# A change to a kernel

A Trainium2 kernel in raw Bass. Each change is traced through the code before it is run; then its result is given, and at the end why.

## The inputs

From the reference program:

~~~python
D_MODEL = 2048
BATCH = 1
SEQ = 256
DEPTH = 1
HEAD_DIM = 128
N_HEAD_SLOTS = 8
DILATED_GROUPS = ((128, 1), (512, 4), (2048, 16))
N_GROUPS = len(DILATED_GROUPS)
ATTN_WIDTH = N_HEAD_SLOTS * HEAD_DIM
POOL_WINDOWS = (2, 4, 8, 16)
N_POOL_GROUPS = len(POOL_WINDOWS)
POOL_WIDTH = D_MODEL // 2
POOL_GROUP = POOL_WIDTH // N_POOL_GROUPS
N_BRANCHES = 2
SPLIT_SIZES = (N_GROUPS * ATTN_WIDTH,
               N_GROUPS * ATTN_WIDTH,
               N_GROUPS * ATTN_WIDTH,
               ATTN_WIDTH,
               POOL_WIDTH,
               POOL_WIDTH,
               N_BRANCHES * D_MODEL)
IN_WIDTH = sum(SPLIT_SIZES)
DEEPNORM_ALPHA = (2.0 * DEPTH) ** 0.25
DEEPNORM_BETA = (8.0 * DEPTH) ** -0.25
LN_EPS = 1e-5
NEG_INF = -1e30
kernel_name = "hybrid_dilated_attn_pool_gated_deepnorm"
_drawn_inputs = setup_inputs
def setup_inputs(seed: int = 0) -> dict:
    key = jax.random.key(seed)
    ks = jax.random.split(key, 11)
    f32 = jnp.float32
    x = jax.random.normal(ks[0], (BATCH, SEQ, D_MODEL), f32)
    w_in = jax.random.normal(ks[1], (DEPTH, D_MODEL, IN_WIDTH), f32) * D_MODEL ** -0.5
    b_gate = jax.random.normal(ks[2], (DEPTH, N_BRANCHES * D_MODEL), f32) * 0.02
    w_pool = jax.random.normal(ks[3], (DEPTH, N_POOL_GROUPS, POOL_GROUP, POOL_GROUP), f32) * POOL_GROUP ** -0.5
    pool_scale = 1.0 + 0.02 * jax.random.normal(ks[4], (DEPTH, POOL_WIDTH), f32)
    w_proj_attn = jax.random.normal(ks[5], (DEPTH, ATTN_WIDTH, D_MODEL), f32) * ATTN_WIDTH ** -0.5 * DEEPNORM_BETA
    w_proj_pool = jax.random.normal(ks[6], (DEPTH, POOL_WIDTH, D_MODEL), f32) * POOL_WIDTH ** -0.5 * DEEPNORM_BETA
    w_out = jax.random.normal(ks[7], (DEPTH, D_MODEL, D_MODEL), f32) * D_MODEL ** -0.5 * DEEPNORM_BETA
    ln_gamma = 1.0 + 0.02 * jax.random.normal(ks[8], (DEPTH, D_MODEL), f32)
    ln_beta = 0.02 * jax.random.normal(ks[9], (DEPTH, D_MODEL), f32)
    return {"x": x, "w_in": w_in, "b_gate": b_gate, "w_pool": w_pool, "pool_scale": pool_scale,
            "w_proj_attn": w_proj_attn, "w_proj_pool": w_proj_pool, "w_out": w_out,
            "ln_gamma": ln_gamma, "ln_beta": ln_beta}
def setup_inputs(seed=0):
    import zlib
    import numpy as np
    out = dict(_drawn_inputs(seed))
    spreads = {}
    factors = {'b_gate': 8.0,
     'pool_scale': 8.0,
     'w_proj_attn': 3.109,
     'ln_gamma': 2.862,
     'ln_beta': 2.783}
    for name, (base, spread) in spreads.items():
        noise = np.random.default_rng([zlib.crc32(name.encode()), seed]).standard_normal(out[name].shape)
        drawn = base * np.exp(spread * noise) if base else spread * noise
        out[name] = __import__('jax').numpy.asarray(drawn.astype(out[name].dtype))
    for name, factor in factors.items():
        out[name] = (out[name] * factor).astype(out[name].dtype)
    return out
~~~

## The kernel

This version passes the check below. Parts that the changes do not touch are left out, as marked.

~~~python
from contextlib import ExitStack
import numpy as np
import concourse.bass as bass
from concourse import mybir
F32 = mybir.dt.float32
F32R = mybir.dt.float32r
ALU = mybir.AluOpType
ACT = mybir.ActivationFunctionType
P = 128
SEQ = 256
D_MODEL = 2048
HEADS = 8
HEAD_DIM = 128
DILATED = ((128, 1), (512, 4), (2048, 16))
GROUPS = len(DILATED)
POOL_WINDOWS = (2, 4, 8, 16)
POOL_GROUP = 256
POOL_WIDTH = D_MODEL // 2
POOL_TILES = POOL_WIDTH // P
POOL_STEPS = 4
POOL_COEFS = POOL_STEPS + 1
LN_EPS = 1e-5
ALPHA = 2.0 ** 0.25
SCALE = HEAD_DIM ** -0.5
NEG_INF = -1e30
TT = SEQ // P
KT = D_MODEL // P
OT = D_MODEL // P
HALF = KT // 2
CHUNK = KT * P
RING = 3
AHEAD = 2
WARM_UP = 10
PIECES = tuple((k, k + 2) for k in range(0, KT, 2))
ABREAST = RING
SIDE_BY_SIDE = 5
APART = (ABREAST - 1, ABREAST)
PIECE_COLS = SEQ + ABREAST * P
A_STEPS, A_CHUNKS = HEADS, 12
B_STEPS, B_CHUNKS = 4, 12
A_BANKED = A_CHUNKS - GROUPS
POOL_MAP = A_STEPS * A_CHUNKS
B_FIRST = POOL_MAP + 1
C_FIRST = B_FIRST + B_STEPS * B_CHUNKS
CHUNKS = C_FIRST + OT
BLOCK = 512
ROWS = 5
BLOCKS = D_MODEL // BLOCK
BLOCK_CHUNKS = OT // BLOCKS
BLOCK_KT = KT // BLOCK_CHUNKS
FROM = 1
V_FIRST, Z_ATTN, U_POOL, Z_POOL = 6, 9, 10, 11
SCORES_AFTER, SOFTMAX_SUM, PT_AFTER, PT_SPLIT = 6, 7, 8, 9
assert V_FIRST % RING == 0 and GROUPS == RING
KEYS = SEQ + (GROUPS - 1) * P
PT_BANKS = 2
PAD = 16
assert all(dilation % TT == 0 for _, dilation in DILATED[1:])
TOKENS = np.arange(SEQ).reshape(P, TT).T.reshape(-1)
def banked(n, j):
    if n == 0:
        return j - min(max(j - V_FIRST, 0), GROUPS)
    return A_STEPS * A_BANKED + n - B_FIRST + j
def banked_per(n):
    return A_BANKED if n == 0 else B_CHUNKS
def layer_kernel(nc, first_d, x_d, stream_d, bias_d, scale_d, gamma_d, rows_d, row_kind_d, ident_d, mask_d,
                 coef_d, inv_d, beta_d, out_d):
    with ExitStack() as ctx:
        def sem(name):
            return ctx.enter_context(nc.semaphore(name))
        def psum(name, shape):
            return ctx.enter_context(nc.psum_tensor(name, shape, F32))
        arena = ctx.enter_context(nc.sbuf_tensor("arena", [P, 206 * 256], F32))
        del arena
        base = nc.sbuf_base - 206 * 1024
        base = (base + 31) // 32 * 32
        def place(at, items):
            made = []
            for name, shape, dt in items:
                made.append(nc.alloc_sbuf_tensor_at(name, [P] + shape, dt, offset=at))
                at += 4 * int(np.prod(shape))
            return at, made
        at, (xt, w_raw, w_hi, w_lo, ident, coef, gate_bias, half_bias, pool_scale,
             nmax, smax, den, rden, stats, mv, rstd, shift_parts, shift,
             row_kind) = place(base, [
                 ("xt", [KT, 2, SEQ], F32R),
                 ("w_raw", [RING, CHUNK], F32), ("w_hi", [RING, CHUNK], F32R),
                 ("w_lo", [RING, CHUNK], F32R), ("ident", [P], F32),
                 ("coef", [POOL_TILES * POOL_COEFS], F32), ("gate_bias", [2 * OT], F32),
                 ("half_bias", [2 * OT], F32), ("pool_scale", [POOL_TILES], F32),
                 ("nmax", [8], F32), ("smax", [8], F32), ("den", [8], F32), ("rden", [8], F32),
                 ("stats", [TT, 2 * BLOCKS, 6], F32), ("mv", [TT, 8], F32), ("rstd", [8], F32),
                 ("shift_parts", [TT, 8], F32), ("shift", [8], F32),
                 ("row_kind", [8], F32)])
        at_ya = at
        at, (ya,) = place(at_ya, [("ya", [HEADS, 2, SEQ], F32R)])
        at_p = at
        at, (p_hi, p_lo) = place(at_p, [("p_hi", [POOL_TILES, SEQ], F32R),
                                        ("p_lo", [POOL_TILES, SEQ], F32R)])
        at_szp = at
        at, (szp, corr, gate_f, th_gate, gate, mixed_f, sum_f) = place(at, [
            ("szp", [POOL_TILES, SEQ], F32), ("corr", [2, SEQ], F32), ("gate_f", [2, SEQ], F32),
            ("th_gate", [2, SEQ], F32), ("gate", [2, SEQ], F32), ("mixed_f", [SEQ], F32),
            ("sum_f", [SEQ], F32)])
        at_phase = at
        end_a, (q_hi, q_lo, keys, v_hi, v_lo, mask, s_sb, pt, mixed_corr, silu_za,
                qk_f, u_pad, pool_a, pool_b, inv) = place(at_phase, [
                    ("q_hi", [GROUPS, SEQ], F32R), ("q_lo", [GROUPS, SEQ], F32R),
                    ("keys", [GROUPS, 2, SEQ], F32R),
                    ("v_hi", [TT, GROUPS * P], F32R),
                    ("v_lo", [TT, GROUPS * P], F32R), ("mask", [TT, KEYS], F32),
                    ("s_sb", [TT, KEYS], F32), ("pt", [PT_BANKS, 2, 512], F32R),
                    ("mixed_corr", [SEQ], F32), ("silu_za", [SEQ], F32),
                    ("qk_f", [2, SEQ], F32), ("u_pad", [PAD + SEQ], F32), ("pool_a", [PAD + SEQ], F32),
                    ("pool_b", [PAD + SEQ], F32), ("inv", [POOL_TILES, PAD], F32)])
        _, (first_raw,) = place(at_ya + 2048, [("first_raw", [KT * PIECE_COLS], F32)])
        assert at_ya + 2048 + KT * PIECE_COLS * 4 <= at_phase
        _, (zeros,) = place(at_ya, [("zeros", [512], F32R)])
        end_b, (yp, merged) = place(at_phase, [
            ("yp", [POOL_TILES, 2, SEQ], F32R), ("merged", [OT, 2, SEQ], F32R)])
        _, (yp_f,) = place(end_b - 2 * 2 * SEQ * 4, [("yp_f", [2, 2 * SEQ], F32)])
        _, (res,) = place(at_p, [("res", [TT, D_MODEL], F32)])
        _, (gamma, rows) = place(at_ya, [("gamma", [D_MODEL], F32), ("rows", [D_MODEL], F32)])
        _, (rows_hi, rows_signed) = place(at_phase, [
            ("rows_hi", [D_MODEL], F32), ("rows_signed", [D_MODEL], F32)])
        _, (shift_rows, row_parts) = place(at_szp, [
            ("shift_rows", [TT, P], F32R), ("row_parts", [D_MODEL], F32R)])
        _, (last_hi, last_lo, beta, shifted) = place(base, [
            ("last_hi", [CHUNK], F32R), ("last_lo", [CHUNK], F32R), ("beta", [D_MODEL], F32),
            ("shifted", [2, BLOCK], F32)])
        _, (corr_pair, pair_f) = place(at_szp, [("corr_pair", [2, SEQ], F32), ("pair_f", [2, SEQ], F32)])
        assert max(end_a, end_b) <= nc.sbuf_usable_end, (end_a, end_b, nc.sbuf_usable_end)
        proj_ps = psum("proj_ps", [P, 2, 512])
        attn_ps = psum("attn_ps", [P, 4 * 512])
        value_ps = psum("value_ps", [P, 512])
        mixed_ps = psum("mixed_ps", [P, 512])
        v_ps = (attn_ps[:, 1536:1536 + GROUPS * P], value_ps[:, 0:GROUPS * P])
        proj_pair = attn_ps[:, 0:1024].rearrange("p (b c) -> p b c", b=2)
        def block_sum(c, t):
            return (value_ps, mixed_ps)[t] if c % 2 == 0 else attn_ps[:, (2 + t) * 512:(3 + t) * 512]
        HALF_BLOCK = BLOCK // 2
        def last_sum(h):
            return attn_ps[:, 3 * 512:3 * 512 + HALF_BLOCK] if h == 0 else mixed_ps[:, 0:HALF_BLOCK]
        def norm_shift(c):
            return attn_ps[:, c * 512:(c + 1) * 512] if c < 2 else proj_ps[:, c - 2, :]
# ... lines 146 to 155 left out
        lo_split = sem("lo_split")
        chunk_done = sem("chunk_done")
# ... lines 158 to 160 left out
        bias_ready = sem("bias_ready")
# ... lines 162 to 173 left out
        mixed_free = sem("mixed_free")
        y_split = sem("y_split")
        pool_split = sem("pool_split")
        pool_ready = sem("pool_ready")
        yp_f_ready = sem("yp_f_ready")
        yp_hi_done = sem("yp_hi_done")
# ... lines 180 to 194 left out
        N_CONSTS = 6
        CONSTS = 16 * N_CONSTS
        block = ctx.enter_context(nc.Block())
        def piece_cols(q):
            return slice(PIECES[q][0] * P, PIECES[q][1] * P)
        def piece_raw(q):
            return first_raw[:, PIECES[q][0] * PIECE_COLS:PIECES[q][1] * PIECE_COLS]
        def piece_x(q):
            before, upto = PIECES[q]
            return piece_raw(q)[:, 0:(upto - before) * SEQ].rearrange("p (k s) -> p k s", s=SEQ)
        def piece_w(q):
            before, upto = PIECES[q]
            return piece_raw(q)[:, (upto - before) * SEQ:(upto - before) * PIECE_COLS].rearrange(
                "p (n c) -> p n c", n=ABREAST)
        def parts_of(q):
            return [slice(n, n + 1) for n in range(ABREAST)] if q == 0 else [slice(0, ABREAST)]
        def parts_done(n, q):
            return n + 1 if q == 0 else ABREAST + q
        def apart(j):
            return attn_ps[:, (j - APART[0]) * 512:(j - APART[0] + 1) * 512]
        def landed(eng, n, j, i, per):
            eng.wait_ge(raw_landed[(n + j) % RING], 16 * ((n + j) // RING) + i * (16 * per // RING))
        @block.sync
        def _(sp):
            def load(slot, chunk):
                sp.dma_start(w_raw[:, slot, :], stream_d[chunk, :, :]).then_inc(raw_landed[slot], 16)
            for q, (before, upto) in enumerate(PIECES):
                lies = slice(P * before * PIECE_COLS, P * upto * PIECE_COLS)
# ... lines 223 to 229 left out
            with sp.Fori(1, whole) as i:
                for j in range(RING):
                    sp.wait_ge(lo_split, i * (2 * RING) + 2 * (j + 1))
                    sp.dma_start(w_raw[:, j, :],
                                 stream_d[bass.ds(i * RING + (RING + j), 1), :, :]
                                 .rearrange("a p n -> (a p) n")).then_inc(raw_landed[j], 16)
            for n in range(RING * (whole + 1), CHUNKS):
                sp.wait_ge(lo_split, 2 * (n - RING + 1))
                load(n % RING, n)
            for n in range(TT * BLOCKS):
# ... lines 240 to 244 left out
        def _(pe):
            mm, turn = nc.tensor.matmul, nc.tensor.transpose
            ring_hi = w_hi[:, :, :].rearrange("p r c -> p (r c)")
            ring_lo = w_lo[:, :, :].rearrange("p r c -> p (r c)")
            def product(out, a_hi, a_lo, b_hi, b_lo, first=True, last=True):
                mm(out, a_hi, b_hi, start=first, stop=False)
                mm(out, a_hi, b_lo, start=False, stop=False)
                return mm(out, a_lo, b_hi, start=False, stop=last)
            def k_tile(bank, tile, slot, k, first, last):
                cols = slice(k * P, (k + 1) * P)
                mm(bank, w_hi[:, slot, cols], tile.rearrange("p a s -> p (a s)"), start=first, stop=False)
                return mm(bank[:, SEQ:2 * SEQ], w_lo[:, slot, cols], tile[:, 0, :], start=False, stop=last)
            def chunk(n, j, i, per, moving):
                slot = (n + j) % RING
                for half in range(2):
                    pe.wait_ge(lo_split, 2 * (n + j) + half + 1 + i * (2 * per))
                    for k in range(half * HALF, (half + 1) * HALF):
                        bank, tile, first, last = moving(k)
                        done = k_tile(bank, tile, slot, k, first, last)
                done.then_inc(chunk_done, 1)
            def next_bank(n, j, i):
                pe.wait_ge(proj_free, FROM + banked(n, j) + i * banked_per(n))
            def from_x(bank):
                return lambda k: (proj_ps[:, bank, :], xt[:, k, :, :], k == 0, k == KT - 1)
            def first_bank(n):
                return apart(n) if n in APART else proj_ps[:, n, :]
            def first_part(n, q):
                pe.wait_ge(x_lo_done, q + 1)
                pe.wait_ge(piece_lo_done, parts_done(n, q))
                for k in range(*PIECES[q]):
                    done = k_tile(first_bank(n), xt[:, k, :, :], n, k, k == 0, k == KT - 1)
                return done
            def first_chunks():
                for q in range(SIDE_BY_SIDE):
                    for n in range(ABREAST):
                        first_part(n, q)
                for n in range(ABREAST):
                    for q in range(SIDE_BY_SIDE, len(PIECES)):
                        done = first_part(n, q)
                    done.then_inc(chunk_done, 1)
            def scores(i):
                pe.wait_ge(qk_split, i * (2 * GROUPS) + 2 * GROUPS)
                pe.wait_ge(pt_split, FROM + i * PT_BANKS)
                for t in range(TT):
                    q = slice(t * P, (t + 1) * P)
                    out = attn_ps[:, t * 512:(t + 1) * 512].rearrange("p (a c) -> p a c", a=2)
                    for g in range(1, GROUPS):
                        cols = slice((g - 1) * P, g * P)
                        mm(out[:, :, cols], q_hi[:, g, q], keys[:, g, :, q], start=True, stop=False)
                        mm(out[:, 1, cols], q_lo[:, g, q], keys[:, g, 0, q], start=False, stop=True)
                for t in range(TT):
                    q = slice(t * P, (t + 1) * P)
                    done = product(attn_ps[:, 1024 + t * SEQ:1024 + (t + 1) * SEQ], q_hi[:, 0, q], q_lo[:, 0, q],
                                   keys[:, 0, 0, :], keys[:, 0, 1, :])
                done.then_inc(scores_ready, 1)
            def turn_probs(i):
                pe.wait_ge(consts_landed, CONSTS)
                pe.wait_ge(probs_ready, i * 2 + 2)
                for kt in range(TT):
                    for t in range(TT):
                        done = turn(attn_ps[:, kt * SEQ + t * P:kt * SEQ + (t + 1) * P],
                                    s_sb[:, t, kt * P:(kt + 1) * P], ident[:, :])
                done.then_inc(pt_ready, 1)
                for g in range(1, GROUPS):
                    for t in range(TT):
                        done = turn(attn_ps[:, g * SEQ + SEQ + t * P:g * SEQ + SEQ + (t + 1) * P],
                                    s_sb[:, t, (g + 1) * P:(g + 2) * P], ident[:, :])
                done.then_inc(pt_ready, 1)
            def values(j, i):
                n = V_FIRST + j
                pe.wait_ge(lo_split, 2 * n + 2 + i * (2 * A_CHUNKS))
                if j == 0:
                    pe.wait_ge(v_split, FROM + i * TT)
                before, upto = j * KT // GROUPS, (j + 1) * KT // GROUPS
                for k in range(before, upto):
# ... lines 320 to 324 left out
                    if j > 0 and k == before:
                        done.then_inc(chunk_done, 1)
                if j == GROUPS - 1:
                    done.then_inc(chunk_done, 1)
            def mix(i):
                pe.wait_ge(pt_split, FROM + i * PT_BANKS + PT_BANKS)
                pe.wait_ge(v_split, FROM + i * TT + TT)
                pe.wait_ge(mixed_free, FROM + i)
                out = mixed_ps[:, :].rearrange("p (a q) -> p a q", a=2)
                tiles = [(0, 0)] + [(g, kt) for g in range(1, GROUPS) for kt in range(TT)] + [(0, 1)]
                for g, kt in tiles:
                    v = slice(g * P, (g + 1) * P)
                    if g == 0:
                        queries, bank, cols = slice(0, SEQ), 0, slice(kt * SEQ, (kt + 1) * SEQ)
                    else:
                        queries, bank = slice(kt * P, (kt + 1) * P), 1
                        cols = slice((g - 1) * SEQ + kt * P, (g - 1) * SEQ + (kt + 1) * P)
                    mm(out[:, :, queries], v_hi[:, kt, v], pt[:, bank, :, cols],
                       start=(g, kt) == tiles[0], stop=False)
                    done = mm(out[:, 1, queries], v_lo[:, kt, v], pt[:, bank, 0, cols],
                              start=False, stop=(g, kt) == tiles[-1])
                done.then_inc(mixed_ready, 1)
            pe.wait_ge(zeros_ready, 1)
            for _ in range(WARM_UP):
                mm(mixed_ps[:, :], zeros[:, 0:P], zeros[:, :], start=True, stop=True)
            pe.sem_inc(chunk_done, FROM)
            def head(i, first):
                for j in range(A_CHUNKS):
                    if first and j < ABREAST:
                        if j == 0:
                            first_chunks()
                    elif V_FIRST <= j < V_FIRST + GROUPS:
                        values(j - V_FIRST, i)
                    elif first and j in APART:
                        chunk(0, j, i, A_CHUNKS, lambda k: (apart(ABREAST), xt[:, k, :, :], k == 0, k == KT - 1))
                    else:
                        chunk(0, j, i, A_CHUNKS, from_x(j % 2))
                    if not (first and j < ABREAST):
                        next_bank(0, j, i)
                    if j == SCORES_AFTER:
                        scores(i)
                    if j == PT_AFTER:
                        turn_probs(i)
                mix(i)
            head(0, True)
            with pe.Fori(1, A_STEPS) as i:
                head(i, False)
            pe.wait_ge(lo_split, 2 * POOL_MAP + 2)
            pe.wait_ge(pool_split, POOL_TILES)
            slot = POOL_MAP % RING
            for g in range(POOL_TILES // 2):
                for m in range(2):
                    for kk in range(2):
                        cols = slice((g * 2 + kk) * POOL_GROUP + m * P, (g * 2 + kk) * POOL_GROUP + (m + 1) * P)
                        last = product(attn_ps[:, g * 512 + m * SEQ:g * 512 + (m + 1) * SEQ],
                                       w_hi[:, slot, cols], w_lo[:, slot, cols],
                                       p_hi[:, 2 * g + kk, :], p_lo[:, 2 * g + kk, :],
                                       first=(kk == 0), last=(kk == 1))
                last.then_inc(pool_ready if g < POOL_TILES // 2 - 1 else chunk_done, 1)
            next_bank(B_FIRST, 0, 0)
            def from_y(k):
                bank, kk = k // HALF, k % HALF
                return (attn_ps[:, bank * 512:(bank + 1) * 512], (ya, yp)[bank][:, kk, :, :],
                        kk == 0, kk == HALF - 1)
            with pe.Fori(0, B_STEPS) as i:
                for j in range(B_CHUNKS):
                    bank = (B_FIRST + j) % 2
                    if j % 3 < 2:
                        chunk(B_FIRST, j, i, B_CHUNKS, from_x(bank))
                    else:
                        pe.wait_ge(y_split, HEADS)
                        pe.wait_ge(yp_split, POOL_TILES // 2)
                        chunk(B_FIRST, j, i, B_CHUNKS, from_y)
                    next_bank(B_FIRST, j, i)
            def out_weights(n, part):
                return (last_hi, last_lo)[part][:, :] if n == CHUNKS - 1 else (w_hi, w_lo)[part][:, n % RING, :]
            def out_products(n, kk, t):
                c, k = (n - C_FIRST) // BLOCK_CHUNKS, (n - C_FIRST) % BLOCK_CHUNKS * BLOCK_KT + kk
                cols, tokens = slice(kk * BLOCK, (kk + 1) * BLOCK), slice(t * P, (t + 1) * P)
                if k == 0 and c >= 2:
                    pe.wait_ge(rows_added, TT * (c - 2) + t + 1)
                return product(block_sum(c, t)[:, :], merged[:, k, 0, tokens], merged[:, k, 1, tokens],
                               out_weights(n, 0)[:, cols], out_weights(n, 1)[:, cols], k == 0, k == KT - 1)
            pe.wait_ge(merged_split, OT - 1)
            for n in range(C_FIRST, CHUNKS - BLOCK_CHUNKS):
                if n == C_FIRST + BLOCK_CHUNKS - 1:
                    pe.wait_ge(merged_split, OT)
                for kk in range(BLOCK_KT):
                    if kk % 2 == 0:
                        pe.wait_ge(lo_split, 2 * n + kk // 2 + 1)
                    for t in range(TT):
                        done = out_products(n, kk, t)
                done.then_inc(chunk_done, 1)
            for n in range(CHUNKS - BLOCK_CHUNKS, CHUNKS):
                for kk in range(BLOCK_KT):
                    if kk % 2 == 0:
                        pe.wait_ge(lo_split, 2 * n + kk // 2 + 1)
                    done = out_products(n, kk, 0)
            done.then_inc(first_rows_done, 1)
# ... lines 424 to 435 left out
            for c in range(1, BLOCKS):
                mm(norm_shift(c)[:, :], shift_rows[0:ROWS, 1, :], row_parts[0:ROWS, c * BLOCK:(c + 1) * BLOCK],
                   start=True, stop=True).then_inc(norm_shift_ready, 1)
        @block.scalar
        def _(act):
            activation = nc.scalar.activation
            def hi_part(slot, half):
                cols = slice(half * HALF * P, (half + 1) * HALF * P)
                activation(w_hi[:, slot, cols], w_raw[:, slot, cols], ACT.Copy).then_inc(hi_split, 1)
            def split_hi(n, j, i, per):
                landed(act, n, j, i, per)
                if n or j >= RING or per:
                    act.wait_ge(chunk_done, FROM + n + j - AHEAD + i * per)
                for half in range(2):
                    hi_part((n + j) % RING, half)
            def correction(n, j, i, per, pair=False, own_bank=False):
                act.wait_ge(chunk_done, FROM + n + j + 1 + i * per)
                if pair:
                    act.wait_ge(proj_free, FROM + banked(n, j) - 2 + i * banked_per(n))
                    activation(corr_pair[:, :, :], proj_pair[:, :, SEQ:2 * SEQ], ACT.Copy).then_inc(act_evac, 1)
                else:
                    b = (n + j) % 2
                    source = (apart(j) if own_bank else proj_ps[:, b, :])[:, SEQ:2 * SEQ]
                    activation(corr[:, b, :], source, ACT.Copy).then_inc(act_evac, 1)
                act.wait_ge(proj_free, FROM + banked(n, j) + i * banked_per(n))
            for q, (before, upto) in enumerate(PIECES):
                act.wait_ge(piece_landed[q], 16)
                activation(xt[:, before:upto, 0, :], piece_x(q), ACT.Copy).then_inc(x_hi_done, 1)
                for n in parts_of(q):
                    activation(w_hi[:, n, piece_cols(q)], piece_w(q)[:, n, :], ACT.Copy).then_inc(piece_hi_done, 1)
            act.sem_inc(hi_split, 2 * ABREAST)
            def exp_probs(i):
                act.wait_ge(max_ready, i + 1)
                for t in range(TT):
                    activation(s_sb[:, t, :], s_sb[:, t, :], ACT.Exp, bias=nmax[:, t:t + 1], scale=SCALE,
                               accum_out=den[:, t:t + 1]).then_inc(exp_done, 1)
            def v_hi_parts(i):
                act.wait_ge(chunk_done, FROM + V_FIRST + GROUPS + i * A_CHUNKS)
                for t in range(TT):
                    activation(v_hi[:, t, :], v_ps[t][:, :], ACT.Copy).then_inc(v_hi_done, 1)
            def head(i, first):
                for j in range(A_CHUNKS):
                    if j == SOFTMAX_SUM:
                        exp_probs(i)
                    if j == PT_SPLIT:
                        for b in range(PT_BANKS):
                            act.wait_ge(pt_ready, i * PT_BANKS + b + 1)
                            activation(pt[:, b, 0, :], attn_ps[:, b * 512:(b + 1) * 512],
                                       ACT.Copy).then_inc(pt_hi_done, 1)
                    if not first or j > 0:
                        split_hi(0, j + AHEAD, i, A_CHUNKS)
                    if j == V_FIRST + GROUPS - 1:
                        v_hi_parts(i)
                    if j == Z_ATTN:
                        act.wait_ge(proj_free, FROM + banked(0, j) + i * A_BANKED)
                    if not V_FIRST <= j < V_FIRST + GROUPS:
                        correction(0, j, i, A_CHUNKS, own_bank=first and j in APART)
                    if j in (Z_ATTN, Z_POOL):
                        act.wait_ge(proj_free, FROM + banked(0, j) + 1 + i * A_BANKED)
                        z = int(j == Z_POOL)
                        activation(th_gate[:, z, :], gate_f[:, z, :], ACT.Tanh, scale=0.5).then_inc(tanh_done, 1)
                act.wait_ge(mixed_ready, i + 1)
                activation(mixed_corr[:, :], mixed_ps[:, SEQ:2 * SEQ], ACT.Copy).then_inc(mixed_corr_done, 1)
            head(0, True)
            with act.Fori(1, A_STEPS) as i:
                head(i, False)
            split_hi(POOL_MAP, AHEAD, 0, 0)
            act.wait_ge(chunk_done, FROM + POOL_MAP + 1)
            act.dma_start(res[:, :, :], x_d).then_inc(tail_landed, 16)
            for g in range(POOL_TILES // 2):
                act.wait_ge(yp_f_ready, g + 1)
                activation(yp[:, 2 * g:2 * g + 2, 0, :],
                           yp_f[:, g % 2, :].rearrange("p (m s) -> p m s", m=2), ACT.Copy).then_inc(yp_hi_done, 1)
            act.wait_ge(bias_ready, 1)
            with act.Fori(0, B_STEPS) as i:
                for j in range(B_CHUNKS):
                    split_hi(B_FIRST, j + AHEAD, i, B_CHUNKS)
                    correction(B_FIRST, j, i, B_CHUNKS, pair=j % 3 == 2)
                    if j % 3 < 2:
                        act.wait_ge(proj_free, FROM + banked(B_FIRST, j) + 1 + i * B_CHUNKS)
                        activation(th_gate[:, j % 3, :], gate_f[:, j % 3, :], ACT.Tanh,
                                   bias=half_bias[:, bass.ds(i * 4 + ((j % 3) * OT + j // 3), 1)],
                                   scale=0.5).then_inc(tanh_done, 1)
            act.wait_ge(chunk_done, FROM + C_FIRST)
            act.dma_start(gamma[:, :], gamma_d).then_inc(tail_landed, 16)
            act.dma_start(beta[:, :], beta_d).then_inc(tail_landed, 16)
            act.dma_start(rows[0:ROWS, :], rows_d).then_inc(tail_landed, 16)
            act.dma_start(row_kind[0:ROWS, 0:2], row_kind_d).then_inc(tail_landed, 16)
            whole = (OT - AHEAD) // RING
            with act.Fori(0, whole) as i:
                for j in range(RING):
                    split_hi(C_FIRST, j + AHEAD, i, RING)
            for e in range(whole * RING + AHEAD, OT - 1):
                split_hi(C_FIRST, e, 0, 0)
            landed(act, CHUNKS - 1, 0, 0, 0)
            for half in range(2):
                cols = slice(half * HALF * P, (half + 1) * HALF * P)
                activation(last_hi[:, cols], w_raw[:, (CHUNKS - 1) % RING, cols], ACT.Copy).then_inc(hi_split, 1)
            activation(rstd[:, 4:5], ident[:, 0:1], ACT.Sqrt)
            for t in range(TT):
                act.wait_ge(var_ready, t + 1)
                activation(rstd[:, t:t + 1], mv[:, t, 2:3], ACT.Sqrt).then_inc(std_ready, 1)
            act.wait_ge(row_turned, 1)
            activation(shift_rows[0:ROWS, 1, :], value_ps[0:ROWS, 0:P], ACT.Copy).then_inc(shift_rows_ready, 1)
        @block.vector
        def _(dve):
            tt, ts = nc.vector.tensor_tensor, nc.vector.tensor_scalar
            stt, copy = nc.vector.scalar_tensor_tensor, nc.vector.tensor_copy
            class Chain:
                count, per, i = 0, 0, 0
                def ready(self):
                    dve.wait_ge(vec, self.count + (self.i * self.per if self.per else 0))
                def add(self, ins):
                    ins.then_inc(vec, 1)
                    self.count += 1
                def link(self, ins):
                    self.add(ins)
                    self.ready()
            chain = Chain()
            for counted in (proj_free, pt_split, v_split, mixed_free):
                dve.sem_inc(counted, FROM)
            def lo_part(slot, half):
                cols = slice(half * HALF * P, (half + 1) * HALF * P)
                tt(w_lo[:, slot, cols], w_raw[:, slot, cols], w_hi[:, slot, cols].bitcast(F32),
                   ALU.subtract).then_inc(lo_split, 1)
            def split_lo(n, j, i, per):
                slot = (n + j) % RING
                for half in range(2):
                    dve.wait_ge(hi_split, 2 * (n + j) + half + 1 + i * (2 * per))
                    lo_part(slot, half)
            def halves_summed(dst, n, j, i, own_bank=False):
                dve.wait_ge(act_evac, banked(n, j) + 1 + i * banked_per(n))
                source = (apart(j) if own_bank else proj_ps[:, (n + j) % 2, :])[:, 0:SEQ]
                tt(dst, source, corr[:, (n + j) % 2, :], ALU.add).then_inc(proj_free, 1)
            def freed(n, j, i):
                dve.wait_ge(proj_free, FROM + banked(n, j) + 1 + i * banked_per(n))
            nc.vector.memset(zeros[:, :].bitcast(F32), 0.0).then_inc(zeros_ready, 1)
            for q, (before, upto) in enumerate(PIECES):
# ... lines 574 to 576 left out
                for n in parts_of(q):
                    dve.wait_ge(piece_hi_done, parts_done(n.stop - 1 if q == 0 else 0, q))
                    tt(w_lo[:, n, piece_cols(q)], piece_w(q)[:, n, :],
                       w_hi[:, n, piece_cols(q)].bitcast(F32), ALU.subtract).then_inc(piece_lo_done, 1)
            dve.sem_inc(lo_split, 2 * ABREAST)
            for pad in (u_pad, pool_a, pool_b):
                chain.add(nc.vector.memset(pad[:, 0:PAD], 0.0))
            chain.ready()
            def sigmoid(z, count, i, per):
                dve.wait_ge(tanh_done, count + i * per)
                chain.link(ts(gate[:, z, :], th_gate[:, z, :], 0.5, 0.5, ALU.mult, ALU.add))
            def masked_max(i):
# ... lines 589 to 604 left out
                chain.link(tt(smax[:, 0:TT], smax[:, 0:TT], smax[:, TT:2 * TT], ALU.max))
                ts(nmax[:, 0:2], smax[:, 0:2], -SCALE, None, ALU.mult).then_inc(max_ready, 1)
            def normalise(i):
                dve.wait_ge(exp_done, i * 2 + 2)
                chain.link(nc.vector.reciprocal(rden[:, 0:2], den[:, 0:2]))
                for t in range(TT):
                    ts(s_sb[:, t, :], s_sb[:, t, :], rden[:, t:t + 1], None, ALU.mult).then_inc(probs_ready, 1)
            def pool(h):
                src = u_pad
# ... lines 614 to 625 left out
                chain.link(copy(hi, in_halves(sum_f[:, :])))
                tt(lo, in_halves(sum_f[:, :]), hi.bitcast(F32), ALU.subtract).then_inc(pool_split, 1)
            def in_halves(row):
                return row.rearrange("p (n a) -> p a n", a=TT)
            def tile_of(t, tile):
                return t[:, bass.ds(tile, 1), :].rearrange("p a s -> p (a s)")
            def split(src, parts, tile, signal):
                both = parts[:, bass.ds(tile, 1), :, :].rearrange("p a b s -> p (a b) s")
                chain.link(copy(both[:, 0, :], src))
                tt(both[:, 1, :], src, both[:, 0, :].bitcast(F32), ALU.subtract).then_inc(signal, 1)
            per_a = 28
            start_a = chain.count
            def head(i, first):
                for j in range(A_CHUNKS):
                    if j == SOFTMAX_SUM:
                        normalise(i)
                    if j == PT_SPLIT:
                        for b in range(PT_BANKS):
                            dve.wait_ge(pt_hi_done, i * PT_BANKS + b + 1)
                            tt(pt[:, b, 1, :], attn_ps[:, b * 512:(b + 1) * 512],
                               pt[:, b, 0, :].bitcast(F32), ALU.subtract).then_inc(pt_split, 1)
                    if j == Z_POOL:
                        freed(0, U_POOL, i)
                        pool(i)
                    if not first or j > 0:
                        split_lo(0, j + AHEAD, i, A_CHUNKS)
                    if j < V_FIRST:
                        g = j // 2
                        hi, lo = ((q_hi[:, g, :], q_lo[:, g, :]), (keys[:, g, 0, :], keys[:, g, 1, :]))[j % 2]
                        halves_summed(qk_f[:, j % 2, :], 0, j, i, own_bank=first and j in APART)
                        freed(0, j, i)
                        chain.link(copy(hi, qk_f[:, j % 2, :]))
                        tt(lo, qk_f[:, j % 2, :], hi.bitcast(F32),
                           ALU.subtract).then_inc(qk_split, 1)
                    if j == SCORES_AFTER:
                        masked_max(i)
                    if j == Z_ATTN:
                        halves_summed(gate_f[:, 0, :], 0, j, i)
                        sigmoid(0, 1, i, 2)
                        chain.add(tt(silu_za[:, :], gate_f[:, 0, :], gate[:, 0, :], ALU.mult))
                    if j == V_FIRST + GROUPS - 1:
                        for t in range(TT):
                            dve.wait_ge(v_hi_done, i * TT + t + 1)
                            tt(v_lo[:, t, :], v_ps[t][:, :], v_hi[:, t, :].bitcast(F32),
                               ALU.subtract).then_inc(v_split, 1)
                    if j == U_POOL:
                        dve.wait_ge(act_evac, banked(0, j) + 1 + i * banked_per(0))
                        main, rest = (row.rearrange("p (a n) -> p a n", a=TT)
                                      for row in (proj_ps[:, j % 2, 0:SEQ], corr[:, j % 2, :]))
                        tt(in_halves(u_pad[:, PAD:PAD + SEQ]), main, rest, ALU.add).then_inc(proj_free, 1)
                    if j == Z_POOL:
                        halves_summed(gate_f[:, 1, :], 0, j, i)
                        sigmoid(1, 2, i, 2)
                        chain.add(stt(out=tile_of(szp, i), in0=gate_f[:, 1, :],
                                      scalar=pool_scale[:, bass.ds(i, 1)], in1=gate[:, 1, :],
                                      op0=ALU.mult, op1=ALU.mult))
                dve.wait_ge(mixed_corr_done, i + 1)
                tt(mixed_f[:, :], mixed_ps[:, 0:SEQ], mixed_corr[:, :], ALU.add).then_inc(mixed_free, 1)
                dve.wait_ge(mixed_free, FROM + i + 1)
                chain.link(tt(mixed_f[:, :], mixed_f[:, :], silu_za[:, :], ALU.mult))
                split(mixed_f[:, :], ya, i, y_split)
            head(0, True)
            assert chain.count - start_a == per_a, chain.count - start_a
            chain.count, chain.per = start_a, per_a
            with dve.Fori(1, A_STEPS) as i:
                chain.i = i
                head(i, False)
            assert chain.count - start_a == per_a, chain.count - start_a
            chain.count, chain.per = start_a + per_a * A_STEPS, 0
            split_lo(POOL_MAP, AHEAD, 0, 0)
            ts(half_bias[:, :], gate_bias[:, :], 0.5, None, ALU.mult).then_inc(bias_ready, 1)
            for g in range(POOL_TILES // 2):
                if g < POOL_TILES // 2 - 1:
                    dve.wait_ge(pool_ready, g + 1)
                else:
                    dve.wait_ge(chunk_done, FROM + POOL_MAP + 1)
                if g >= 2:
                    dve.wait_ge(yp_split, g - 1)
                tt(yp_f[:, g % 2, :], attn_ps[:, g * 512:(g + 1) * 512],
                   szp[:, 2 * g:2 * g + 2, :].rearrange("p a s -> p (a s)"), ALU.mult).then_inc(yp_f_ready, 1)
                if g % 2 == 1:
                    for b in (g - 1, g):
                        dve.wait_ge(yp_hi_done, b + 1)
                        tt(yp[:, 2 * b:2 * b + 2, 1, :], yp_f[:, b % 2, :].rearrange("p (m s) -> p m s", m=2),
                           yp[:, 2 * b:2 * b + 2, 0, :].bitcast(F32), ALU.subtract).then_inc(yp_split, 1)
            per_b = 4 * 5
            start_b = chain.count
            with dve.Fori(0, B_STEPS) as i:
                chain.i, chain.per = i, per_b
                for j in range(B_CHUNKS):
                    split_lo(B_FIRST, j + AHEAD, i, B_CHUNKS)
                    tanhs = 2 * A_STEPS + j // 3 * 2
                    if j % 3 < 2:
                        if j % 3 == 1:
                            sigmoid(0, tanhs + 1, i, 2 * B_STEPS)
                        halves_summed(gate_f[:, j % 3, :], B_FIRST, j, i)
                    else:
                        sigmoid(1, tanhs + 2, i, 2 * B_STEPS)
                        dve.wait_ge(act_evac, banked(B_FIRST, j) + 1 + i * B_CHUNKS)
                        tt(pair_f[:, :, :], proj_pair[:, :, 0:SEQ], corr_pair[:, :, :],
                           ALU.add).then_inc(proj_free, 1)
                        freed(B_FIRST, j, i)
                        chain.link(tt(pair_f[:, :, :], pair_f[:, :, :], gate[:, :, :], ALU.mult))
                        chain.link(tt(sum_f[:, :], pair_f[:, 0, :], pair_f[:, 1, :], ALU.add))
                        split(sum_f[:, :], merged, i * 4 + j // 3, merged_split)
            assert chain.count - start_b == per_b, chain.count - start_b
            chain.count, chain.per = start_b + per_b * B_STEPS, 0
            def add_rows(c, t):
                at = res[:, t, c * BLOCK:(c + 1) * BLOCK]
                stt(out=at, in0=at, scalar=ALPHA, in1=block_sum(c, t)[:, :],
                    op0=ALU.mult, op1=ALU.add).then_inc(rows_added, 1)
            def statistics(c, t):
                dve.wait_ge(rows_added, TT * c + t + 1)
                chain.add(nc.vector.bn_stats(stats[:, t, c, :], res[:, t, c * BLOCK:(c + 1) * BLOCK]))
            def times_gamma(c, t):
                at = res[:, t, c * BLOCK:(c + 1) * BLOCK]
                chain.add(tt(at, at, gamma[:, c * BLOCK:(c + 1) * BLOCK], ALU.mult))
            def last_half(h):
                cols = slice((BLOCKS - 1) * BLOCK + h * HALF_BLOCK, (BLOCKS - 1) * BLOCK + (h + 1) * HALF_BLOCK)
                at = res[:, 1, cols]
                dve.wait_ge(last_rows_done, h + 1)
                stt(out=at, in0=at, scalar=ALPHA, in1=last_sum(h), op0=ALU.mult, op1=ALU.add).then_inc(rows_added, 1)
                dve.wait_ge(rows_added, TT * (BLOCKS - 1) + 1 + h + 1)
                chain.add(nc.vector.bn_stats(stats[:, 1, BLOCKS - 1 + h, :], at))
                if h == 1:
                    variance(1)
                chain.ready()
                chain.add(tt(at, at, gamma[:, cols], ALU.mult))
            def variance(t):
                chain.ready()
                chain.link(nc.vector.bn_aggr(mv[:, t, 0:2], stats[:, t, 0:BLOCKS + t, :].rearrange("p a s -> p (a s)")))
                ts(mv[:, t, 2:3], mv[:, t, 1:2], LN_EPS, None, ALU.add).then_inc(var_ready, 1)
            def token_rstd(t):
                dve.wait_ge(std_ready, t + 1)
                chain.add(nc.vector.reciprocal(rstd[:, 2 + t:3 + t], rstd[:, t:t + 1]))
            def token_shift(t, parts):
                chain.ready()
                for out in (shift[:, t:t + 1], shift_parts[:, t, 0:1].bitcast(F32R),
                            shift_parts[:, t, 1:2].bitcast(F32R))[0:3 if parts else 1]:
                    chain.add(stt(out=out, in0=mv[:, t, 0:1], scalar=-1.0, in1=rstd[:, 2 + t:3 + t],
                                  op0=ALU.mult, op1=ALU.mult))
                chain.ready()
            def normalise_here(t, c):
                cols = slice(c * BLOCK, (c + 1) * BLOCK)
                at = res[:, t, cols]
                chain.link(stt(out=shifted[:, c % 2, :], in0=gamma[:, cols], scalar=shift[:, t:t + 1],
                               in1=beta[:, cols], op0=ALU.mult, op1=ALU.add))
                stt(out=at, in0=at, scalar=rstd[:, 2 + t:3 + t], in1=shifted[:, c % 2, :],
                    op0=ALU.mult, op1=ALU.add).then_inc(out_ready, 1)
            def normalise_rows(t, c):
                dve.wait_ge(norm_shift_ready, c)
                at = res[:, t, c * BLOCK:(c + 1) * BLOCK]
                stt(out=at, in0=at, scalar=rstd[:, 2 + t:3 + t], in1=norm_shift(c)[:, :],
                    op0=ALU.mult, op1=ALU.add).then_inc(out_ready, 1)
            def split_rows():
                chain.link(copy(rows_hi[0:ROWS, :].bitcast(F32R), rows[0:ROWS, :]))
                chain.link(ts(rows_signed[0:ROWS, :], rows_hi[0:ROWS, :], row_kind[0:ROWS, 1:2], None, ALU.mult))
                stt(out=row_parts[0:ROWS, :], in0=rows[0:ROWS, :], scalar=row_kind[0:ROWS, 0:1],
                    in1=rows_signed[0:ROWS, :], op0=ALU.mult, op1=ALU.add).then_inc(rows_split, 1)
            chain.link(nc.vector.memset(shift_parts[:, :, :], 1.0))
            for e in range(OT - 1):
                if e + AHEAD < OT - 1:
                    split_lo(C_FIRST, e + AHEAD, 0, 0)
                if e + AHEAD == OT - 1:
                    for half in range(2):
                        cols = slice(half * HALF * P, (half + 1) * HALF * P)
                        dve.wait_ge(hi_split, 2 * (CHUNKS - 1) + half + 1)
                        tt(last_lo[:, cols], w_raw[:, (CHUNKS - 1) % RING, cols], last_hi[:, cols].bitcast(F32),
                           ALU.subtract).then_inc(lo_split, 1)
                if e % BLOCK_CHUNKS == BLOCK_CHUNKS - 1:
                    c = e // BLOCK_CHUNKS
                    dve.wait_ge(chunk_done, FROM + C_FIRST + e + 1)
                    dve.wait_ge(tail_landed, 16 * 5)
                    for t in range(TT):
# ... lines 800 to 826 left out
def _mask():
    t, s = TOKENS[:, None], TOKENS[None, :]
    rows = []
    for tile in range(TT):
        own = slice(tile * P, (tile + 1) * P)
        parts = []
        for g, (window, dilation) in enumerate(DILATED):
            sees = (s <= t) & (t - s <= window) & ((t - s) % dilation == 0)
            m = np.where(sees, 0.0, NEG_INF).astype(np.float32)
            parts.append(m[own] if g == 0 else m[own, own])
        rows.append(np.concatenate(parts, axis=1))
    return np.ascontiguousarray(np.stack(rows, axis=1))
def _pool_tables():
    coef = np.zeros((POOL_TILES, POOL_COEFS), np.float32)
    inv = np.zeros((POOL_TILES, PAD), np.float32)
    for tile in range(POOL_TILES):
        w = POOL_WINDOWS[tile * P // POOL_GROUP]
        coef[tile, :int(np.log2(w))] = 1.0
        coef[tile, POOL_STEPS] = 1.0 / w
        inv[tile] = 1.0 / np.minimum(np.arange(1, PAD + 1), w).astype(np.float32)
    return (np.ascontiguousarray(np.broadcast_to(coef.reshape(1, -1), (P, POOL_TILES * POOL_COEFS))),
            np.ascontiguousarray(np.broadcast_to(inv.reshape(1, POOL_TILES, PAD), (P, POOL_TILES, PAD))))
def _tiles(w):
    k, n = w.shape
    return w.reshape(k // P, P, n // P, P).transpose(2, 1, 0, 3)
def _stream(w_in, w_pool, w_proj_attn, w_proj_pool, w_out):
    cols = _tiles(w_in)
# ... lines 854 to 870 left out
    last = w_out.reshape(BLOCK_CHUNKS, BLOCK_KT, P, BLOCKS, BLOCK).transpose(3, 0, 2, 1, 4)
# ... lines 872 to 878 left out
def _first(xt, stream):
    parts = [xt.transpose(1, 0, 2)] + [stream[n].reshape(P, KT, P) for n in range(ABREAST)]
    return np.concatenate([np.concatenate([part[:, before:upto].reshape(P, -1) for part in parts], axis=1).reshape(-1)
                           for before, upto in PIECES])
def kernel(x, w_in, b_gate, w_pool, pool_scale, w_proj_attn, w_proj_pool, w_out, ln_gamma, ln_beta):
# ... lines 884 to 908 left out
    args = [nc.dram_tensor(k, v.shape, mybir.dt.from_np(v.dtype), kind="ExternalInput").ap()
            for k, v in arrays.items()]
    args.append(nc.dram_tensor("out_rows", (TT, P, D_MODEL), F32, kind="ExternalOutput").ap())
# ... lines 912 to 917 left out
~~~

## The check

Each version is built for the chip and then run in the instruction-level simulator with its race detector on. The run must end, and the outputs must be finite and agree with the reference within bounds. A version can fail by a data race, a semaphore race, a deadlock, NaN or inf, wrong values, a read of memory that it has not written, or a refusal by the build. The simulator fills memory that was never written with NaN and refuses most reads of bytes that still belong to an earlier tile.

## Change 1, to the kernel above

~~~diff
--- before.py
+++ after.py
@@ -55,6 +55,7 @@
 KEYS = SEQ + (GROUPS - 1) * P
 PT_BANKS = 2
 PAD = 16
+LINE = 512
 assert all(dilation % TT == 0 for _, dilation in DILATED[1:])
 TOKENS = np.arange(SEQ).reshape(P, TT).T.reshape(-1)
 def banked(n, j):
@@ -92,9 +93,10 @@
                  ("stats", [TT, 2 * BLOCKS, 6], F32), ("mv", [TT, 8], F32), ("rstd", [8], F32),
                  ("shift_parts", [TT, 8], F32), ("shift", [8], F32),
                  ("row_kind", [8], F32)])
-        at_ya = at
+        at_ya = at + (base - at) % LINE
+        skew = LINE - (at_ya - at)
         at, (ya,) = place(at_ya, [("ya", [HEADS, 2, SEQ], F32R)])
-        at_p = at
+        at_p = at + skew
         at, (p_hi, p_lo) = place(at_p, [("p_hi", [POOL_TILES, SEQ], F32R),
                                         ("p_lo", [POOL_TILES, SEQ], F32R)])
         at_szp = at
@@ -116,7 +118,7 @@
         _, (first_raw,) = place(at_ya + 2048, [("first_raw", [KT * PIECE_COLS], F32)])
         assert at_ya + 2048 + KT * PIECE_COLS * 4 <= at_phase
         _, (zeros,) = place(at_ya, [("zeros", [512], F32R)])
-        end_b, (yp, merged) = place(at_phase, [
+        end_b, (yp, merged) = place(at_phase + (base - at_phase) % LINE, [
             ("yp", [POOL_TILES, 2, SEQ], F32R), ("merged", [OT, 2, SEQ], F32R)])
         _, (yp_f,) = place(end_b - 2 * 2 * SEQ * 4, [("yp_f", [2, 2 * SEQ], F32)])
         _, (res,) = place(at_p, [("res", [TT, D_MODEL], F32)])
@@ -348,6 +350,19 @@
             for _ in range(WARM_UP):
                 mm(mixed_ps[:, :], zeros[:, 0:P], zeros[:, :], start=True, stop=True)
             pe.sem_inc(chunk_done, FROM)
+            def pool_map():
+                pe.wait_ge(lo_split, 2 * POOL_MAP + 2)
+                pe.wait_ge(pool_split, POOL_TILES)
+                slot = POOL_MAP % RING
+                for g in range(POOL_TILES // 2):
+                    for m in range(2):
+                        for kk in range(2):
+                            cols = slice((g * 2 + kk) * POOL_GROUP + m * P, (g * 2 + kk) * POOL_GROUP + (m + 1) * P)
+                            last = product(attn_ps[:, g * 512 + m * SEQ:g * 512 + (m + 1) * SEQ],
+                                           w_hi[:, slot, cols], w_lo[:, slot, cols],
+                                           p_hi[:, 2 * g + kk, :], p_lo[:, 2 * g + kk, :],
+                                           first=(kk == 0), last=(kk == 1))
+                    last.then_inc(pool_ready if g < POOL_TILES // 2 - 1 else chunk_done, 1)
             def head(i, first):
                 for j in range(A_CHUNKS):
                     if first and j < ABREAST:
@@ -365,22 +380,14 @@
                         scores(i)
                     if j == PT_AFTER:
                         turn_probs(i)
+            head(0, True)
+            mix(0)
+            with pe.Fori(1, A_STEPS - 1) as i:
+                head(i, False)
                 mix(i)
-            head(0, True)
-            with pe.Fori(1, A_STEPS) as i:
-                head(i, False)
-            pe.wait_ge(lo_split, 2 * POOL_MAP + 2)
-            pe.wait_ge(pool_split, POOL_TILES)
-            slot = POOL_MAP % RING
-            for g in range(POOL_TILES // 2):
-                for m in range(2):
-                    for kk in range(2):
-                        cols = slice((g * 2 + kk) * POOL_GROUP + m * P, (g * 2 + kk) * POOL_GROUP + (m + 1) * P)
-                        last = product(attn_ps[:, g * 512 + m * SEQ:g * 512 + (m + 1) * SEQ],
-                                       w_hi[:, slot, cols], w_lo[:, slot, cols],
-                                       p_hi[:, 2 * g + kk, :], p_lo[:, 2 * g + kk, :],
-                                       first=(kk == 0), last=(kk == 1))
-                last.then_inc(pool_ready if g < POOL_TILES // 2 - 1 else chunk_done, 1)
+            head(A_STEPS - 1, False)
+            pool_map()
+            mix(A_STEPS - 1)
             next_bank(B_FIRST, 0, 0)
             def from_y(k):
                 bank, kk = k // HALF, k % HALF
@@ -494,14 +501,19 @@
                         act.wait_ge(proj_free, FROM + banked(0, j) + 1 + i * A_BANKED)
                         z = int(j == Z_POOL)
                         activation(th_gate[:, z, :], gate_f[:, z, :], ACT.Tanh, scale=0.5).then_inc(tanh_done, 1)
+            def mix_correction(i):
                 act.wait_ge(mixed_ready, i + 1)
                 activation(mixed_corr[:, :], mixed_ps[:, SEQ:2 * SEQ], ACT.Copy).then_inc(mixed_corr_done, 1)
             head(0, True)
-            with act.Fori(1, A_STEPS) as i:
+            mix_correction(0)
+            with act.Fori(1, A_STEPS - 1) as i:
                 head(i, False)
+                mix_correction(i)
+            head(A_STEPS - 1, False)
             split_hi(POOL_MAP, AHEAD, 0, 0)
             act.wait_ge(chunk_done, FROM + POOL_MAP + 1)
             act.dma_start(res[:, :, :], x_d).then_inc(tail_landed, 16)
+            mix_correction(A_STEPS - 1)
             for g in range(POOL_TILES // 2):
                 act.wait_ge(yp_f_ready, g + 1)
                 activation(yp[:, 2 * g:2 * g + 2, 0, :],
@@ -679,21 +691,28 @@
                         chain.add(stt(out=tile_of(szp, i), in0=gate_f[:, 1, :],
                                       scalar=pool_scale[:, bass.ds(i, 1)], in1=gate[:, 1, :],
                                       op0=ALU.mult, op1=ALU.mult))
+            def gated_mix(i):
                 dve.wait_ge(mixed_corr_done, i + 1)
                 tt(mixed_f[:, :], mixed_ps[:, 0:SEQ], mixed_corr[:, :], ALU.add).then_inc(mixed_free, 1)
                 dve.wait_ge(mixed_free, FROM + i + 1)
                 chain.link(tt(mixed_f[:, :], mixed_f[:, :], silu_za[:, :], ALU.mult))
                 split(mixed_f[:, :], ya, i, y_split)
             head(0, True)
+            gated_mix(0)
             assert chain.count - start_a == per_a, chain.count - start_a
             chain.count, chain.per = start_a, per_a
-            with dve.Fori(1, A_STEPS) as i:
+            with dve.Fori(1, A_STEPS - 1) as i:
                 chain.i = i
                 head(i, False)
+                gated_mix(i)
+            assert chain.count - start_a == per_a, chain.count - start_a
+            chain.count, chain.i = start_a, A_STEPS - 1
+            head(A_STEPS - 1, False)
+            split_lo(POOL_MAP, AHEAD, 0, 0)
+            ts(half_bias[:, :], gate_bias[:, :], 0.5, None, ALU.mult).then_inc(bias_ready, 1)
+            gated_mix(A_STEPS - 1)
             assert chain.count - start_a == per_a, chain.count - start_a
             chain.count, chain.per = start_a + per_a * A_STEPS, 0
-            split_lo(POOL_MAP, AHEAD, 0, 0)
-            ts(half_bias[:, :], gate_bias[:, :], 0.5, None, ALU.mult).then_inc(bias_ready, 1)
             for g in range(POOL_TILES // 2):
                 if g < POOL_TILES // 2 - 1:
                     dve.wait_ge(pool_ready, g + 1)
~~~

### Trace

1. Hunks in order.
 - `LINE = 512`: a new constant.
 - `at_ya`, `skew`, `at_p`: move `ya`, `first_raw`, `zeros`, `gamma`, `rows`, then `p_hi`, `p_lo`, `res` and everything after them.
 - `end_b`: `yp`/`merged` start at `at_phase` rounded to LINE; `yp_f` moves with `end_b`.
 - PE: `pool_map()` becomes a function; `mix` leaves `head`; the last head is peeled, with order head(7), pool_map, mix(7). Touches `attn_ps`, `mixed_ps`, `pool_ready`, `chunk_done`, `mixed_ready`.
 - ACT: `mix_correction` is separated; the last one follows the split of chunk 98 and the `res` load.
 - DVE: `gated_mix` is separated; the last one follows the split of chunk 98 and `half_bias`; `chain` bookkeeping is changed.

2. Addresses, relative to `base`. The first list holds 8192 + 3*6144 + 128 + 40 + 64 + 8 + 32 + 96 + 16 + 8 + 16 + 8 + 8 = 27048 words = 108192 bytes, which is 160 mod 512. So `at_ya` = 108544 and `skew` = 512 - 352 = 160. `ya` ends at 124928, and `at_p` = 125088. `at_szp` = 141472; its list is 18432 bytes, so `at_phase` = 159904 (160 mod 512). `yp` starts at 160256 and `end_b` = 160256 + 16384 + 32768 = 209408. `end_a` = 159904 + 42688 = 202592. The arena of 206*1024 = 210944 bytes was itself allocated from the unrounded base, and rounding adds at most 31, so 209439 lies inside it. The assert holds.

3. Does `first_raw` now overlap something still live? It spans `at_ya`+2048 to `at_ya`+43008. `corr` now begins at `at_ya`+41120 and `gate_f` at +43168. ACT first writes `corr` after `chunk_done` FROM+1. Chunk 0 finishes after `first_part(0, 7)`, which waits `x_lo_done` 8 and `piece_lo_done` 3+7 = 10, the full totals of both. All readers of `first_raw` are done by then. `zeros` (2048 bytes) still stops where `first_raw` starts.

4. Other overlays. `res` is 16384 bytes at `at_p`, exactly `p_hi` and `p_lo`; `ya` ends 160 bytes below. `gamma` plus `rows` fill `ya` exactly. `corr_pair`/`pair_f` still lie in `szp`. `rows_hi`/`rows_signed` cover phase bytes 0 to 16384, inside `yp`'s end at 16736. `yp_f` is at phase bytes 45408 to 49504, above the A list's 42688. The 352 pad bytes below `ya` are read under no name.

5. `yp` covers phase bytes 352 to 16736: `q`, `keys`, `v_hi` (12288 to 15360) and the head of `v_lo` (from 15360). `mix(A_STEPS - 1)` now reads `v_hi`/`v_lo` after the pool products. Can ACT write `yp` first? ACT runs `mix_correction(A_STEPS - 1)`, with `act.wait_ge(mixed_ready, i + 1)` at 8, before the `yp` copies, and `mixed_ready` 8 comes from mix(7)'s last matmul. DVE writes the low part of `yp` only after `yp_hi_done`. `merged` covers `pt`, `mixed_corr` and `silu_za`, but DVE writes it in phase B, after `gated_mix(7)`, which waited `mixed_corr_done` 8. The overlay stays ordered.

6. The waits that stood in front of the pool products: mix(7) waited `pt_split` FROM+16, `v_split` FROM+16 and `mixed_free` FROM+7. `pool_map` now runs with only `lo_split` 194 and `pool_split` 8. It writes all four banks of `attn_ps`.
 - Banks 0 and 1 held the transposed probabilities, read by ACT (`pt_hi_done`) and by DVE's `pt_split` subtracts at j=9.
 - Bank 3 held `v_ps[0]`, read by ACT (`v_hi_done`) and by DVE's `v_split` subtracts at j=8.
 - Bank 2 held the group-0 scores; PE has since passed `probs_ready` 16, whose `normalise` consumed the `exp_done` that followed `max_ready`.

 Is there a path from those reads to `pool_map`? The eighth `pool_split` increment is on the final `tt(lo, ...)` of `pool(7)`, called at j=11, after j=8 and j=9 on the same DVE queue. ACT's reads come in by DVE's waits on `pt_hi_done` and `v_hi_done`.

7. What step 6 needs is that earlier DVE reads are over when a later DVE op completes. The Trainium skill's PSUM page calls VectorE's queue strict FIFO, and its VectorE page has the next op, if it is held, wait for the pipe to drain. That page warns that the drain does not make a same-engine read-after-write safe; here the hazard is a read finished before another engine's write, and the increment belongs to a much later completed op. Between them come chunk splits, sums and `chain.link` waits on `vec`, including `chain.link(copy(hi, ...))` just before the signalling subtract. So banks 0, 1 and 3 are free on every schedule, given that in-order completion.

8. Deadlock? Walk the last step.
 - PE head(7) ends at j=11 with `next_bank`: proj_free FROM + 8 + 63.
 - `lo_split` 194 needs chunk 96, split at j=10 (84+10+2). ACT waits there for chunk_done FROM+94, already past.
 - `pool_split` 8 needs pool(7), which needs `freed(0, U_POOL)`: fed by chunk 94 and ACT's evacuation.
 - ACT then splits chunk 98, waiting chunk_done FROM+96 (chunk 95 done), and waits FROM+97, which `pool_map` gives with no further dependency.
 - PE mix(7) needs `pt_split`, `v_split` and `mixed_free` FROM+7, all earlier.
 - ACT `mix_correction(7)` follows; DVE `gated_mix(7)` needs it, and DVE's split of 98 needs only ACT's split of 98.
 - Then `yp_f` on DVE and `yp` on ACT alternate as written.

 No cycle.

9. Ring slots: the pool map is slot 96 % 3 = 0; chunk 98 goes to slot 2. Chunk 99, slot 0 again, is split under chunk_done FROM+97. The `res` load over `p_hi`/`p_lo` also waits FROM+97, after pool_map's last matmul; the TensorE page of the skill says matmuls complete in program order.

10. `chain` values. Step 0: count rises by 28 over head plus `gated_mix`. Loop i=1..6: waits are count + 28i with count restarted at `start_a`; the trip ends at `start_a`+28, as asserted. Peeled: `chain.count, chain.i = start_a, A_STEPS - 1`, per still 28, so the first wait is on `start_a` + 196 plus its links. `half_bias` increments only `bias_ready`, so the assert of 28 holds. Phase B resumes at `start_a` + 224. In the middle trip i=4, mix waits `mixed_free` FROM+4 and DVE raises it to FROM+5, as before.

11. Data kept across the delay: `silu_za` from j=9 and `mixed_f` are not rewritten by pool(7), chunk 98 or `half_bias`. `mixed_ps` is rewritten next by the output products, after `merged_split` OT-1; DVE reached that beyond its own `mixed_free` FROM+8 wait. `y_split` 8 still precedes the `ya` reads. Integer i=7 goes through the same helpers as `head(0, True)` with integer 0.

12. Phase B's `attn_ps` writes wait `yp_split` 4, after every `yp_f` read. The matmul operands are unchanged in type and memory. `pool` and `masked_max` are partly left out; only their place in DVE's order matters here.

13. Weighing: no certain fault appears. The riskiest new access is `pool_map` writing `attn_ps` banks 0, 1 and 3 before mix's `pt_split`/`v_split` waits; `pe.wait_ge(pool_split, POOL_TILES)` closes it through DVE's queue order. The residual risk is a race detector stricter than that order. The forecast is a pass.

Verdict before the run: it passes the check (chance of passing: 87 in 100).

### Result

The version passed the check.

## Why change 1 passed

A near version failed with a data race:

~~~text
RaceCondition: Single-core race (core 0)
WRITE(yp_95) without proper synchronization with prior op READ(v_hi_81) which is PE instruction #3391, but this WRITE is only synchronized with PE instructions through #3390.
Prior Instruction I-1746 :  PE Matmult wait:S[mixed_free]>=8 out=[dt.float32@mixed_ps_set:[[512, 128], [1, 512]]] in=[dt.float32r@pt_85_set:[[2048, 128], [512, 2], [1, 256]], dt.float32r@v_hi_81_set:[[768, 128], [1, 128]]] start_tensor_calc=True stop_tensor_calc=False tile_size=(128, 128) tile_position=(0, 0) 
[cut]
~~~

From that version to this one:

~~~diff
--- before.py
+++ after.py
@@ -514,9 +514,9 @@
             act.wait_ge(chunk_done, FROM + POOL_MAP + 1)
             act.dma_start(res[:, :, :], x_d).then_inc(tail_landed, 16)
+            mix_correction(A_STEPS - 1)
             for g in range(POOL_TILES // 2):
                 act.wait_ge(yp_f_ready, g + 1)
                 activation(yp[:, 2 * g:2 * g + 2, 0, :],
                            yp_f[:, g % 2, :].rearrange("p (m s) -> p m s", m=2), ACT.Copy).then_inc(yp_hi_done, 1)
-            mix_correction(A_STEPS - 1)
             act.wait_ge(bias_ready, 1)
             with act.Fori(0, B_STEPS) as i:
@@ -709,7 +709,9 @@
             chain.count, chain.i = start_a, A_STEPS - 1
             head(A_STEPS - 1, False)
-            chain.ready()
             split_lo(POOL_MAP, AHEAD, 0, 0)
             ts(half_bias[:, :], gate_bias[:, :], 0.5, None, ALU.mult).then_inc(bias_ready, 1)
+            gated_mix(A_STEPS - 1)
+            assert chain.count - start_a == per_a, chain.count - start_a
+            chain.count, chain.per = start_a + per_a * A_STEPS, 0
             for g in range(POOL_TILES // 2):
                 if g < POOL_TILES // 2 - 1:
@@ -726,7 +728,4 @@
                         tt(yp[:, 2 * b:2 * b + 2, 1, :], yp_f[:, b % 2, :].rearrange("p (m s) -> p m s", m=2),
                            yp[:, 2 * b:2 * b + 2, 0, :].bitcast(F32), ALU.subtract).then_inc(yp_split, 1)
-            gated_mix(A_STEPS - 1)
-            assert chain.count - start_a == per_a, chain.count - start_a
-            chain.count, chain.per = start_a + per_a * A_STEPS, 0
             per_b = 4 * 5
             start_b = chain.count
~~~

The weakest place is the overlay. `yp` now starts 352 bytes into the phase area and ends at 16736, so it covers `v_hi` (12288 to 15360) and the start of `v_lo`. The change puts `mix(A_STEPS - 1)` after `pool_map()`, so the last reads of `v_hi` follow the pool products.

In the near version the `yp` copies wait only on `yp_f_ready`, which goes back to `pool_ready` or `chunk_done`; both come from `pool_map()` and say nothing about mix. The line that orders them is `mix_correction(A_STEPS - 1)` in front of the ACT loop: its `act.wait_ge(mixed_ready, i + 1)` asks for 8, given by the last mix matmul. DVE's low parts follow through `yp_hi_done`.

In the near version that call stood after the loop (hunk 1). So did `gated_mix(A_STEPS - 1)` on DVE (hunks 2 and 3), whose wait on `mixed_corr_done` 8 here puts the `yp_f` products behind mix as well. The message names exactly this pair: a `yp` write against the `v_hi` read of a matmul that waits `mixed_free` 8, the first of `mix(7)`, with the write synchronised only one PE instruction short, likely the end of `pool_map()`.

Before the change `mix` stood inside `head`, ahead of the pool products. The rule, a write needs a path from every earlier reader of its bytes, is shown by the message.

On a chip. No chip run of this version is shown, and a pass in the simulator leaves that open.

The trace in hindsight. The forecast was right. Step 5 decided it: it found `yp` over `v_hi` and `v_lo`, and closed the pair with `mixed_ready` at 8. The near run confirms that this wait matters. Recounted: 27048 words, `at_phase` 159904, `end_b` 209408, `lo_split` 194. The 28 chain increments per step rest on the assert, since `masked_max` and `pool` are not fully printed. The pass settles, for the detector, the doubt of steps 6, 7 and 13 about `pool_map` writing banks 0, 1 and 3 behind `pool_split`. Steps 6, 8 and 10 touch `pool`, partly left out; its printed end and the asserts carry them.

To carry over. When a reader is moved later past work whose semaphores release a writer of overlaid memory, check in bytes that the writer's engine still waits, directly or through another engine's waits, before its first write to those bytes, on a signal from that reader's last instruction or from a later compute instruction or drain of the reader's engine.
